# A change to a kernel

A Trainium2 kernel in raw Bass. Each change is traced through the code before it is run; then its result is given, and at the end why.

## The inputs

From the reference program:

~~~python
D_MODEL = 1024
BATCH = 1
SEQ = 128
DEPTH = 2
DEC_BATCH = 1
DEC_SEQ = 256
PAST_LEN = 128
GRID_W = 64
N_EVEN = (DEPTH + 1) // 2
N_ODD = DEPTH // 2
NORM_EPS = 1e-6
ROPE_BASE = 10000.0
HA = 4
DKA = 128
DVA = 128
GLA_CHUNK = 16
HB = 4
DKB = 128
DVB = 128
MLSTM_CHUNK = 64
HQ_C = 8
HKV_C = 2
G_C = HQ_C // HKV_C
HD_C = 64
WINDOW = 128
BAND_BLOCK = 128
H_D = 8
D_CQ = 384
D_C = 256
NOPE = 64
ROPE = 32
VD = 64
Q_BLOCK = 128
D_FF = -(-8 * D_MODEL // (3 * 256)) * 256
MIX_EVEN = HA * DVA + HB * DVB
MIX_ODD = HQ_C * HD_C + H_D * VD
EVEN_SPLITS = (HA * DKA, HA * DKA, HA * DKA, HA * DVA, HA * DVA, HB * DKB, HB * DKB, HB * DVB, HB * DVB, 4 * HB)
ODD_SPLITS = (HQ_C * HD_C, HKV_C * HD_C, HKV_C * HD_C, D_CQ, D_C, ROPE)
P_EVEN = sum(EVEN_SPLITS)
P_ODD = sum(ODD_SPLITS)
F32 = jnp.float32
kernel_name = 'hybrid_diffusion_prefix_trunk_step'
~~~

The reference program's inputs, by name, type and shape:

~~~text
x_prompt: float32 [1, 128, 1024]
x_sample: float32 [1, 256, 1024]
state_hgrn: float32 [1, 1, 2, 4, 128, 128]
state_mlstm_c: float32 [1, 1, 2, 4, 128, 128]
state_mlstm_n: float32 [1, 1, 2, 4, 128]
state_mlstm_m: float32 [1, 1, 2, 4]
cache_swa_k: float32 [1, 1, 128, 2, 64]
cache_swa_v: float32 [1, 1, 128, 2, 64]
cache_mla_ckv: float32 [1, 1, 128, 256]
cache_mla_krope: float32 [1, 1, 128, 32]
c: float32 [1, 1024]
c_ctx: float32 [1024]
w_in_even: float32 [1, 1024, 4624]
hgrn_lower_bounds: float32 [2, 2, 512]
hgrn_norm_g: float32 [1, 128]
mlstm_gate_bias: float32 [1, 4, 4]
mlstm_norm_g: float32 [1, 128]
w_out_even: float32 [1, 1024, 1024]
w_in_odd: float32 [1, 1024, 1440]
swa_sink: float32 [1, 8]
mla_q_norm_g: float32 [1, 384]
mla_w_uq: float32 [1, 384, 768]
mla_kv_norm_g: float32 [1, 256]
mla_w_uk: float32 [1, 256, 512]
mla_w_uv: float32 [1, 256, 512]
w_out_odd: float32 [1, 1024, 1024]
ada_w: float32 [2, 1024, 6144]
ada_b: float32 [2, 6144]
norm1_g: float32 [2, 1024]
norm2_g: float32 [2, 1024]
ffn_w1: float32 [2, 1024, 2816]
ffn_w3: float32 [2, 1024, 2816]
ffn_w2: float32 [2, 2816, 1024]
final_norm_g: float32 [1024]
~~~

## The kernel

This version passes the check below. Parts that the changes do not touch are left out, as marked.

~~~python
from contextlib import ExitStack
import numpy as np
import concourse.bass as bass
from concourse import mybir
F32 = mybir.dt.float32
F32R = mybir.dt.float32r
I32 = mybir.dt.int32
ALU = mybir.AluOpType
ACT = mybir.ActivationFunctionType
AX = mybir.AxisListType
P = 128
D = 1024
DT = D // P
TC = 128
TL = 256
T = TC + TL
NCH = T // P
H = 4
FF = 2816
FT = FF // P
WE = 4624
WO = 1440
EPS = 1e-6
HS = 8
TK = T + P
BIG = 1e30
TURN_LAG, VALUE_LAG = 3, 4
PR = TURN_LAG + 1
LEVELS = [0, 1, 2, 4, 8, 16, 32, 64]
ROWS = {}
# ... lines 31 to 36 left out
NROWS = _n
CONSTS = {}
# ... lines 39 to 43 left out
NCONST = _n
# ... lines 45 to 48 left out
NALL = _n
def shape_constants():
    out = np.zeros((P, NALL), np.float32)
    def put(name, value):
        a, k = CONSTS[name]
        out[:value.shape[0], a:a + k] = value.reshape(value.shape[0], k)
    put("ident", np.eye(P, dtype=np.float32))
    put("ones", np.ones((P, P), np.float32))
    put("strips", np.tile(np.eye(32, 2, dtype=np.float32), (4, 1)))
    pos = np.arange(TL)
    rows, cols = (pos // 64).astype(np.float32), (pos % 64).astype(np.float32)
    for name, d, n in (("swa", 64, 2), ("mla", 32, 4)):
# ... lines 61 to 73 left out
        put(name + "_cos", np.tile(cos, (n, 1)))
        put(name + "_sin", np.tile(sin, (n, 1)))
# ... lines 76 to 86 left out
    rep[96:] = np.tile(np.eye(32, dtype=np.float32), (1, 4))
    put("rep", rep)
    return out
ADA_PLACES = {"start": 4, "norm0": 1, "hgrn_norm": 1, "mlstm": 4, "mlstm_norm": 1, "norm1": 1, "ffn0": 10,
              "norm2": 1, "norm3": 1}
assert sum(ADA_PLACES.values()) == 24
VADA, VADA_UP = 2 * ADA_PLACES["ffn0"], 12
VADA_AT_UP = {3 + 3 * n // 2: n for n in range(VADA_UP)}
VADA_AT_DOWN = {n: VADA_UP + n for n in range(VADA - VADA_UP)}
def ada_pairs(place):
    at = 0
    for name, n in ADA_PLACES.items():
        if name == place:
            return range(at, at + n)
        at += n
    raise KeyError(place)
def plan_units():
    units = []
    add = lambda name, n, kt, cols, first=0: units.extend((name, first + i, kt, cols) for i in range(n))
    def ada(place):
        units.extend((f"ada{p // 12}", 2 * (p % 12) + i, DT, 256) for p in ada_pairs(place) for i in range(2))
# ... lines 108 to 134 left out
def build(nc, I, O):
    units = plan_units()
    RAW, SPLIT = 3, 2
# ... lines 138 to 143 left out
    with ctx:
        def sb(name, shape, dt=F32):
            return ctx.enter_context(nc.sbuf_tensor(name, shape, dt))
        def sem(name):
            return ctx.enter_context(nc.semaphore(name))
        X = sb("X", [P, DT, T])
# ... lines 150 to 156 left out
        ada_b_col = sb("ada_b_col", [P, 96])
        cond = sb("cond", [P, DT, 32])
        ada_row = sb("ada_row", [P, 2, 512])
        mod = sb("mod", [P, 2, 48, 2])
# ... lines 161 to 174 left out
        def overlay(tensors):
            with ExitStack() as phase:
                return [phase.enter_context(nc.sbuf_tensor(n, s, dt)) for n, s, dt in tensors]
        xtok, vec_rows, ada_rows = overlay([
            ("xtok", [P, NCH, D], F32), ("vec_rows", [P, P], F32), ("ada_rows", [96, P], F32)])
        HB = [P, H, T]
# ... lines 181 to 187 left out
            ("ckvf", [P, 2, T], F32), ("cq_hi", [P, 3, T], F32R), ("cq_lo", [P, 3, T], F32R),
            ("ckv_hi", [P, 2, TK], F32R), ("ckv_lo", [P, 2, TK], F32R), ("kr4", [P, TK], F32),
            ("qn", [P, 4, T], F32), ("qr", [P, 2, T], F32), ("kn", [P, 4, TK], F32), ("vm", [P, 4, 512], F32),
            ("krr", [P, T], F32), ("rt", [P, 2, TL], F32), ("pr", [P, PR, 512], F32), ("pT", [P, 2, 512], F32),
            ("cin_k", [P, P], F32), ("cin_c", [P, 256], F32), ("cin_r", [P, 4, 32], F32),
            ("out_k", [P, P], F32), ("out_c", [P, 256], F32), ("out_r", [P, 32], F32), ("st", [P, PR, 5, 4], F32)])
        u_hi, u_lo, sa, uf, vada_sum, vada_raw = overlay([
            ("u_hi", [P, FT, T], F32R), ("u_lo", [P, FT, T], F32R), ("sa", [P, 2, T], F32), ("uf", [P, 2, T], F32),
            ("vada_sum", [P, 4, 2, 256], F32), ("vada_raw", [P, 2, 2048], F32)])
        def cst(name):
            a, k = CONSTS[name]
            return const[:, a:a + k] if a < NCONST else const_odd[:, a - NCONST:a - NCONST + k]
        ident, ones = cst("ident"), cst("ones")
        flat = lambda t: t[:].rearrange("p a b -> p (a b)")
        kt4 = [flat(kf)[:, 0:512], flat(kf)[:, 512:1024], flat(kf)[:, 1024:1536], flat(q)[:, 1024:1536]]
# ... lines 203 to 212 left out
        G = gates[:, 0:48].rearrange("p (c j) -> p c j", c=NCH)
        LF = gates[:, 64:88].rearrange("p (c d h) -> p c d h", c=NCH, d=2)
        LE = gates[:, 96:120].rearrange("p (c d h) -> p c d h", c=NCH, d=2)
        GB = gates[:, 128:176].rearrange("p (c k h) -> p c k h", c=NCH, k=4)
        m_out = gates[0:4, 176:178]
        n_out = flat(SI)[0:1, 512:1536].rearrange("p (d h k) -> p d h k", d=2, h=H)
        QK = flat(kf)[:, 0:1280].rearrange("p (b n) -> p b n", b=2)
# ... lines 220 to 227 left out
        bank = [ctx.enter_context(nc.psum_tensor(f"bank{i}", [P, 512], F32)) for i in range(8)]
        class Ring:
            def __init__(self, name, banks):
                self.name, self.banks, self.n, self.at = name, banks, len(banks), {}
                self.done = sem(name + "_filled")
                self.free = [sem(f"{name}{b}_read") for b in banks]
            def fill(self, pe, key):
                m = self.at[key] = len(self.at)
                if m >= self.n:
                    pe.wait_ge(self.free[m % self.n], m // self.n)
                return bank[self.banks[m % self.n]]
            def filled(self, eng, key):
                eng.wait_ge(self.done, self.at[key] + 1)
                return bank[self.banks[self.at[key] % self.n]]
            def read(self, key):
                return self.free[self.at[key] % self.n]
            def was_read(self, eng, key):
                eng.wait_ge(self.read(key), self.at[key] // self.n + 1)
        dense = Ring("dense", [0, 1, 2])
        adas = Ring("ada", [3, 4])
        misc = Ring("misc", [5, 6, 7])
        pvs = Ring("pv", [4])
        S = {}
        def signal(*names):
            for n in names:
                S[n] = sem(n)
        signal("raw_in0", "raw_in1", "raw_in2", "hi_ready", "lo_ready", "half_used")
        signal("cond_clear", "const_in", "c_in", "rest_in", "rows_in", "adab_in", "small_in", "m0_in", "x_in", "state_in", "c0_in", "cache_in", "odd_in")
        signal("bounds_exp", "vada_part", "vada_ready")
        signal("sq_ready", "rstd_ready", "ht_ready", "hhi_ready", "h_ready")
        signal("uhi_ready", "u_ready")
        signal("pe_own", "dve_own", "act_own")
        signal("bounds_ready", "level_ready", "kfin_ready", "qi_ready",
               "s_out")
        signal("gates_log", "gates_ready", "gates_abs", "rows_m", "rows_done", "A_ready", "k_in_ready", "h_done", "m_sent", "c_sent")
# ... lines 263 to 273 left out
        vada_in = [sem("vada_in0"), sem("vada_in1")]
        raw_in = [S["raw_in0"], S["raw_in1"], S["raw_in2"]]
        first_vada = ada_pairs("ffn0")[0]
# ... lines 277 to 279 left out
        def mix_part(h, tile):
            kind, part, j = tile
            base = 0 if kind == "swa" else 4
            return h[:, base + 2 * j:base + 2 * j + 2, 0:P] if part == "ctx" else h[:, base + j, P:T]
        def mix_bank(bk, tile):
            return bk[:, 0:2 * P].rearrange("p (j t) -> p j t", j=2) if tile[1] == "ctx" else bk[:, 0:2 * P]
        marks = {}
        def mark(mm, key):
            marks[key] = len(marks) + 1
            mm.then_inc(S["half_used"], 1)
# ... lines 290 to 298 left out
                        job_tile.append((kind, "lat", j))
        ends = [(n == 0 or job_tile[n - 1] != job_tile[n], n == len(jobs) - 1 or job_tile[n + 1] != job_tile[n])
                for n in range(len(jobs))]
        def pv_at(n, h):
            kind, heads, t, _, _ = jobs[n]
            return (h - heads[0]) // 2 * P if t == 0 else (t - 1) * P
        vada_at_up = {3 * q + 6: q for q in range(VADA_UP // 2)}
        vada_at_down = {min(2 * q + 2, DT - 1): VADA_UP // 2 + q for q in range((VADA - VADA_UP) // 2)}
        starts = []
        for n, (kind, heads, t, _, _) in enumerate(jobs):
            starts.append({(i, 0) for i in range(2)} if t == 0 else ({(0, 0)} if t == 1 else set()))
        @block.tensor
        def _(pe):
            def raw_unit(u):
                pe.wait_ge(raw_in[u % RAW], raw_need[u])
                return raw[u % RAW][:, 0:2048].rearrange("p (k n) -> p k n", k=DT)
            def weight(u, kt, k, c, n=P):
                at = units[u][3] * k + c
                return w_hi[split_index[u] % SPLIT][:, at:at + n], w_lo[split_index[u] % SPLIT][:, at:at + n]
            def three(out, terms, first=True, last=True):
                for j, (s_hi, s_lo, m_hi, m_lo) in enumerate(terms):
                    pe.matmul(out, s_hi, m_hi, start=first and j == 0, stop=False)
                    pe.matmul(out, s_hi, m_lo, start=False, stop=False)
                    mm = pe.matmul(out, s_lo, m_hi, start=False, stop=last and j == len(terms) - 1)
                return mm
            def unit_ready(u):
                pe.wait_ge(S["lo_ready"], split_index[u] + 1)
            def features(key, u, c, k_tiles=DT, x=(h_hi, h_lo), n=T):
                out = dense.fill(pe, key)[:, 0:n]
                unit_ready(u)
                three(out, [(*weight(u, k_tiles, k, c), x[0][:, k, 0:n], x[1][:, k, 0:n]) for k in range(k_tiles)])\
                    .then_inc(dense.done, 1)
                release[u] = (dense.done, dense.at[key] + 1)
            def first_features(keys, u, ready):
                outs = [dense.fill(pe, key)[:, 0:T] for key in keys]
                unit_ready(u)
                for k in range(DT):
                    pe.wait_ge(S["h_ready"], ready + k + 1)
                    for i, out in enumerate(outs):
                        mm = three(out, [(*weight(u, DT, k, i * P), h_hi[:, k, :], h_lo[:, k, :])], k == 0, k == DT - 1)
                        if k == DT - 1:
                            mm.then_inc(dense.done, 1)
                release[u] = (dense.done, dense.at[keys[1]] + 1)
            def tokens(key, u, c, n, chunk, k_tiles=DT, x=(h_hi, h_lo), out=None, more=False, last=True):
                bk = dense.fill(pe, key) if out is None else out[0]
                at = 0 if out is None else out[1]
# ... lines 345 to 358 left out
            def turn(ring, key, parts):
                bk = ring.fill(pe, key)
                for at, src in parts:
                    rows, cols = src.shape
                    tr = pe.transpose(bk[0:cols, at:at + rows], src, const[0:rows, 0:rows])
                tr.then_inc(ring.done, 1)
            def vada_columns(q):
                out = adas.fill(pe, ("vada", q))
                pe.wait_ge(S["vada_ready"], 2 * q + 2)
                for j in range(4):
                    for c in range(2):
                        part = vada_sum[:, (2 * q + j // 2) % 4, c, j % 2 * P:j % 2 * P + P]
                        mm = pe.matmul(out[:, 2 * j + c:2 * j + c + 1], part, ones[:, 0:1],
                                       start=j == 0 and c == 0, stop=True, skip_group_check=True)
                mm.then_inc(adas.done, 1)
            def strips(out, i, w):
                for k in range(DT):
                    g = k % 4
                    mm = pe.matmul(out[32 * g:32 * g + 32, 256 * i:256 * i + 256], cond[:, k, :], w[:, k, :],
                                   start=i == 0 and k < 4, stop=k >= 4, skip_group_check=True)
                return mm
            columns_made = [0]
            def columns_to(end):
                while columns_made[0] < end:
                    p = columns_made[0]
                    out = adas.fill(pe, ("mod", p))
                    adas.was_read(pe, ("ada", p))
                    for j in range(4):
                        mm = pe.matmul(out[:, 2 * j:2 * j + 2], ada_row[:, p % 2, j * P:j * P + P], cst("strips"),
                                       start=j == 0, stop=True, skip_group_check=True)
                    mm.then_inc(adas.done, 1)
                    columns_made[0] += 1
            def modulation(place, pairs=None, between=None):
                for p in (ada_pairs(place) if pairs is None else pairs):
                    out = adas.fill(pe, ("ada", p))
                    for i in range(2):
                        u = number[(f"ada{p // 12}", 2 * (p % 12) + i)]
                        mm = strips(out, i, raw_unit(u))
                        if i == 0:
                            mark(mm, ("ada", p))
                            release[u] = (S["half_used"], marks[("ada", p)])
                            if between is not None:
                                between()
                                between = None
                    mm.then_inc(adas.done, 1)
                    release[u] = (adas.done, adas.at[("ada", p)] + 1)
                    columns_to(p)
            def stat(n):
                out = misc.fill(pe, ("stat", n))
                for i in range(2):
                    pe.wait_ge(S["sq_ready"], 2 * n + i + 1)
                    mm = pe.matmul(out[:, 0:T], ones, sq[:, i, :], start=i == 0, stop=i == 1)
                mm.then_inc(misc.done, 1)
            def out_projection(l, ready):
                first_features([("out", l, m) for m in range(2)], number[(f"out{l}", 0)], ready)
                for m in range(2, DT):
                    features(("out", l, m), number[(f"out{l}", m // 2)], m % 2 * P)
            def ffn(l, ready):
                first_features([("gate", l, 0), ("up", l, 0)], number[(f"up{l}", 0)], ready)
                for f in range(1, FT):
                    u = number[(f"up{l}", f)]
                    features(("gate", l, f), u, 0)
                    features(("up", l, f), u, P)
                    if f == 1:
                        columns_to(first_vada if l == 0 else 24)
                    if l == 0 and f in vada_at_up:
                        vada_columns(vada_at_up[f])
                for m in range(DT):
                    out = dense.fill(pe, ("down", l, m))[:, 0:T]
                    for half in range(2):
                        u = number[(f"down{l}", 2 * m + half)]
                        unit_ready(u)
                        for k in range(11):
                            f = 11 * half + k
                            if m == 0:
                                pe.wait_ge(S["u_ready"], FT * l + f + 1)
                            mm = three(out, [(*weight(u, 11, k, 0), u_hi[:, f, :], u_lo[:, f, :])],
                                       f == 0, f == FT - 1)
                        if half == 0:
                            mark(mm, ("half", l, m))
                            release[u] = (S["half_used"], marks[("half", l, m)])
                    mm.then_inc(dense.done, 1)
                    release[u] = (dense.done, dense.at[("down", l, m)] + 1)
                    if l == 0 and m in vada_at_down:
                        vada_columns(vada_at_down[m])
            pe.wait_ge(S["const_in"], 16)
            pe.wait_ge(S["c_in"], 32)
            turn(misc, "cond", [(0, vec_rows[0:2 * DT, :])])
            misc.was_read(pe, "cond")
            modulation("start", range(0, 1))
            pe.wait_ge(S["x_in"], 32)
# ... lines 450 to 458 left out
            out = misc.fill(pe, "rowb")
            pe.matmul(out[:, 0:32], ones[0:1, :], row_in[:, :], start=True, stop=True).then_inc(misc.done, 1)
            modulation("start", range(1, 3))
            stat(0)
# ... lines 463 to 469 left out
            def level(i):
                pe.wait_ge(S["level_ready"], i + 1)
                for c in range(NCH):
                    out = misc.fill(pe, ("level", i, c))
                    for h in range(H):
                        mm = pe.matmul(out[:, h * P:(h + 1) * P], Kd[:, h, c * P:(c + 1) * P],
                                       Qd[:, h, c * P:(c + 1) * P], start=h == 0, stop=h == H - 1,
                                       skip_group_check=True)
                    mm.then_inc(misc.done, 1)
# ... lines 479 to 554 left out
            def mix_norm(kind, n0, place, squares):
                pairs = ada_pairs(place)
                for h in range(H):
                    modulation(place, pairs[h:h + 1])
                    pe.wait_ge(S["mo_sq"], n0 + h + 1)
                    out = misc.fill(pe, (kind, h))
                    pe.matmul(out[:, 0:T], ones, squares[:, h, :], start=True, stop=True).then_inc(misc.done, 1)
            mix_norm("hg_norm", 0, "hgrn_norm", hg_sq)
            def qk(h):
                bk = dense.fill(pe, ("qk", h))
                blocks = [(0, 0), (1, 1), (1, 2), (2, 2)]
                for i, (s, t) in enumerate(blocks):
                    mm = pe.matmul(bk[:, i * P:(i + 1) * P], km[:, h, s * P:(s + 1) * P], qm[:, h, t * P:(t + 1) * P],
                                   start=i == 0, stop=i == 3, skip_group_check=True)
                mm.then_inc(dense.done, 1)
                bk = dense.fill(pe, ("qk10", h))
                pe.matmul(bk[:, 0:P], km[:, h, 2 * P:3 * P], qm[:, h, P:2 * P], start=True, stop=True)\
                    .then_inc(dense.done, 1)
            def decays(j):
# ... lines 574 to 577 left out
                M = row_M[:, d, :]
# ... lines 579 to 587 left out
            def sums(j):
# ... lines 589 to 619 left out
                pe.matmul(bk[0:1, P:2 * P], Ew[:, j % 2, at:at + 1], k_tok[:, h * P:(h + 1) * P],
                          start=False, stop=True, skip_group_check=True).then_inc(misc.done, 1)
            qk(0)
            pe.wait_ge(S["rows_done"], 2)
# ... lines 624 to 630 left out
                sums(j)
                modulation("mlstm", ada_pairs("mlstm")[j:j + 1])
            mix_norm("ml_norm", 4, "mlstm_norm", ml_sq)
            out_projection(0, 8)
            modulation("norm1", between=lambda: stat(1))
            ffn(0, 16)
            columns_made[0] = first_vada + VADA // 2
            modulation("norm2", between=lambda: stat(2))
            in1 = lambda i: number[("in1", i)]
            first_features([("qc", 0), ("qc", 1)], in1(0), 24)
            for j in range(2, 4):
                features(("qc", j), in1(1), j % 2 * P)
            features(("kc",), in1(2), 0)
# ... lines 644 to 648 left out
            def rotate(key, matrix, src):
                out = misc.fill(pe, key)
                pe.matmul(out[:, 0:TL], matrix, src, start=True, stop=True).then_inc(misc.done, 1)
# ... lines 652 to 656 left out
            def norm_of(key, k_tiles, n0):
                out = misc.fill(pe, key)
                for k in range(k_tiles):
                    pe.wait_ge(S["cq_sq"], n0 + k + 1)
                    mm = pe.matmul(out[:, 0:T], ones, sq[:, k % 2, :], start=k == 0, stop=k == k_tiles - 1)
                    if k < k_tiles - 1:
                        mark(mm, (key, k))
                mm.then_inc(misc.done, 1)
# ... lines 665 to 734 left out
            def turned(n, job):
                kind, heads, t, k0, nk = job
                pe.wait_ge(S["p_ready"], n + 1)
                w = len(heads) * nk
                turn(misc, ("pT", n), [(i * P, pr[:, n % PR, i * P:(i + 1) * P]) for i in range(w // P)])
# ... lines 740 to 826 left out
        def _(pool):
            for s, u in enumerate(split_units):
                n = units[u][2] * units[u][3]
                pool.wait_ge(S["hi_ready"], s + 1)
                pool.tensor_tensor(w_lo[s % SPLIT][:, 0:n], raw[u % RAW][:, 0:n],
                                   w_hi[s % SPLIT][:, 0:n].bitcast(F32), ALU.subtract).then_inc(S["lo_ready"], 1)
        @block.scalar
        def _(act):
            own = [0]
            split_at = [0]
            def step(ins):
                own[0] += 1
                ins.then_inc(S["act_own"], 1)
                act.wait_ge(S["act_own"], own[0])
            def split_to(end):
                while split_at[0] < min(end, len(split_units)):
                    s = split_at[0]
                    u = split_units[s]
                    n = units[u][2] * units[u][3]
                    act.wait_ge(raw_in[u % RAW], raw_need[u])
                    if s >= SPLIT:
                        act.wait_ge(*release[split_units[s - SPLIT]])
                    act.activation(w_hi[s % SPLIT][:, 0:n], raw[u % RAW][:, 0:n], ACT.Copy)\
                        .then_inc(S["hi_ready"], 1)
                    split_at[0] += 1
            def ahead(name, i, last=None):
                s = split_index[number[(name, i)]]
                split_to(min(s + SPLIT, last if last is not None else s + SPLIT))
            def end_of(name, n):
                return split_index[number[(name, n - 1)]] + 1
            def evacuate(ring, key, dst, src, func=ACT.Copy, **kw):
                bk = ring.filled(act, key)
                act.activation(dst, src(bk), func, **kw).then_inc(ring.read(key), 1)
            def square(src, i):
                act.activation(sq[:, i % 2, :], src, ACT.Square).then_inc(S["cq_sq"], 1)
            def norm(n, base):
                act.activation(table_col[:, :], eps_col[:, :], ACT.Ln)
                bk = misc.filled(act, ("stat", n))
                act.activation(rstd[:, 0, :], bk[:, 0:T], ACT.Ln, bias=eps_col[:, :], scale=1.0 / D)\
                    .then_inc(misc.read(("stat", n)), 1)
                misc.was_read(act, ("stat", n))
                act.activation(rstd[:, 0, :], rstd[:, 0, :], ACT.Exp, scale=-0.5).then_inc(S["rstd_ready"], 1)
                if n == 0:
                    split_to(SPLIT)
                if n < 4:
                    l, k = n // 2, 3 * (n % 2)
                    for m in range(DT):
                        act.wait_ge(S["ht_ready"], base + m + 1)
                        for c, a, b in ((1, 0, TC), (0, TC, T)):
                            ins = act.activation(h_hi[:, m, a:b], ht[:, m % 2, a:b], ACT.Identity,
                                                 bias=mod[:, l, 8 * k + m, c:c + 1])
                        ins.then_inc(S["hhi_ready"], 1)
            def out_projection(l, n):
                for m in range(DT):
                    ahead(f"out{l}", m // 2, end_of(f"up{l}", FT))
                split_to(split_index[number[(f"up{l}", 0)]] + SPLIT)
            def fetch_vada(step_key):
                if step_key in fetch_at:
                    n = fetch_at[step_key]
                    if n >= 2:
                        act.wait_ge(S["vada_ready"], n - 1)
                    p = first_vada + n // 2
                    at = 256 * (2 * (p % 12) + n % 2)
                    act.dma_start(vada_raw[:, n % 2, :].rearrange("p (k n) -> p k n", k=DT),
                                  I["ada_w"][p // 12].rearrange("(k p) n -> p k n", p=P)[:, :, at:at + 256])\
                        .then_inc(vada_in[n % 2], 16)
            def ffn(l, n):
                end = end_of(f"up{l}", FT)
                for f in range(FT):
                    ahead(f"up{l}", f)
                    if l == 0:
                        fetch_vada(("up", f))
                    bk = dense.filled(act, ("gate", l, f))
                    if f >= 2:
                        dense.was_read(act, ("up", l, f - 2))
                    act.activation(sa[:, f % 2, :], bk[:, 0:T], ACT.Silu).then_inc(dense.read(("gate", l, f)), 1)
                    dense.was_read(act, ("up", l, f))
                    act.activation(u_hi[:, f, :], uf[:, f % 2, :], ACT.Copy).then_inc(S["uhi_ready"], 1)
                for m in range(DT):
                    if l == 0:
                        fetch_vada(("down", m))
                    split_to(split_index[number[(f"down{l}", 2 * m + 1)]] + SPLIT)
                split_to(end_of(f"down{l}", 16) + SPLIT)
            def load_rows(name):
                at, k = ROWS[name]
                a = I[name]
                src = {1: lambda: a.rearrange("(r e) -> r e", e=P),
                       2: lambda: a.rearrange("n (r e) -> (n r) e", e=P),
                       3: lambda: a.rearrange("n d (r e) -> (n d r) e", e=P),
                       5: lambda: a.rearrange("b n d h e -> (b n d h) e")}[len(a.shape)]()
                act.dma_start(vec_rows[at:at + k, :], src)\
                    .then_inc(S["c_in" if name in ("c", "c_ctx") else "rows_in"], 16)
# ... lines 919 to 922 left out
            act.activation(cond[:, :, 0:2], bk[:, 0:2 * DT].rearrange("p (c k) -> p k c", c=2), ACT.Silu)\
                .then_inc(misc.read("cond"), 1)
            for name in list(ROWS)[2:]:
                load_rows(name)
# ... lines 927 to 935 left out
            act.wait_ge(S["bounds_ready"], 1)
            act.activation(bound_exp[:, 0:2, :], bound_exp[:, 0:2, :], ACT.Exp).then_inc(S["bounds_exp"], 1)
            split_to(1)
            norm(0, 0)
# ... lines 940 to 987 left out
            def head_rms(kind, src, squares):
                for h in range(H):
                    act.activation(squares[:, h, :], src[:, h, :], ACT.Square).then_inc(S["mo_sq"], 1)
                for h in range(H):
                    bk = misc.filled(act, (kind, h))
                    act.activation(squares[:, h, :], bk[:, 0:T], ACT.Ln, bias=eps_col[:, :], scale=1.0 / P)\
                        .then_inc(misc.read((kind, h)), 1)
                for h in range(H):
                    misc.was_read(act, (kind, h))
                    act.activation(squares[:, h, :], squares[:, h, :], ACT.Exp, scale=-0.5)\
                        .then_inc(S["mo_rstd"], 1)
            def head_high(h, base):
                act.wait_ge(S["ht_ready"], base + h + 1)
                act.activation(h_hi[:, base - 8 + h, :], ht[:, h % 2, :], ACT.Copy).then_inc(S["hhi_ready"], 1)
# ... lines 1002 to 1011 left out
            def take_qk(h):
                if h >= 2:
                    act.wait_ge(S["A_ready"], 2 * (h - 1))
                evacuate(dense, ("qk", h), QK[:, h % 2, 0:512], lambda b: b[:, :])
                evacuate(dense, ("qk10", h), QK[:, h % 2, 512:640], lambda b: b[:, 0:P])
            def decays(j):
                h, d = j // 2, j % 2
                bk = dense.filled(act, ("M", j))
                if j >= 2:
                    act.wait_ge(S["k_in_ready"], j - 1)
                    misc.filled(act, ("C", j - 2))
                cuts = (0, P, T, 512) if d == 0 else (0, P, 2 * P, 512)
                for c in range(NCH):
                    e = act.activation(Ew[:, j % 2, cuts[c]:cuts[c + 1]], bk[:, cuts[c]:cuts[c + 1]], ACT.Exp,
                                       scale=-1.0, bias=GB[:, c, d, h:h + 1])
                e.then_inc(dense.read(("M", j)), 1)
# ... lines 1028 to 1055 left out
            act.wait_ge(S["c_sent"], 32)
            ffn(0, 2)
            cache = [(cin_k[:], I["cache_swa_k"].rearrange("b n t h e -> (b n t) (h e)")),
                     (vt[:, 3, :], I["cache_swa_v"].rearrange("b n t h e -> (b n t) (h e)")),
                     (cin_c[:], I["cache_mla_ckv"].rearrange("b n t e -> (b n t) e"))]
            cache += [(cin_r[:, i, :], I["cache_mla_krope"].rearrange("b n t e -> (b n t) e")) for i in range(4)]
            adas.filled(act, ("vada", VADA // 2 - 1))
            act.dma_start(const_odd[:, :], I["shape_constants"][:, NCONST:NALL]).then_inc(S["odd_in"], 16)
            for dst, src in cache:
                act.dma_start(dst, src).then_inc(S["cache_in"], 16)
            norm(2, 24)
            end = end_of("uv", 2)
            for j in range(4):
# ... lines 1069 to 1174 left out
        def _(dve):
# ... lines 1176 to 1178 left out
            def step(ins):
                own[0] += 1
                ins.then_inc(S["dve_own"], 1)
                dve.wait_ge(S["dve_own"], own[0])
            biases_made = [0]
            def biases_to(end):
                while biases_made[0] < end:
                    p = biases_made[0]
                    l, t = p // 12, 4 * (p % 12)
                    bk = adas.filled(dve, ("mod", p))
                    dve.tensor_tensor(mod[:, l, t:t + 4, :], bk[:, 0:8].rearrange("p (j c) -> p j c", c=2),
                                      ada_b_col[:, 48 * l + t:48 * l + t + 4].unsqueeze(2).to_broadcast([P, 4, 2]),
                                      ALU.add).then_inc(adas.read(("mod", p)), 1)
                    adas.was_read(dve, ("mod", p))
                    biases_made[0] += 1
            def modulation(place, pairs=None):
                for p in (ada_pairs(place) if pairs is None else pairs):
                    bk = adas.filled(dve, ("ada", p))
                    if ("mod", p - 2) in adas.at:
                        adas.filled(dve, ("mod", p - 2))
                    dve.tensor_copy(ada_row[:, p % 2, :], bk[:, :]).then_inc(adas.read(("ada", p)), 1)
                    biases_to(p)
            def gains(n):
                l, k = n // 2, 1 + 3 * (n % 2)
                step(dve.tensor_scalar(gain[:, n], mod[:, l, 8 * k:8 * k + 8, :], 1.0, None, ALU.add))
                g = vec[:, ROWS[f"norm{n % 2 + 1}_g"][0] + 8 * l:][:, 0:8]
                step(dve.tensor_tensor(gain[:, n], gain[:, n], g.unsqueeze(2).to_broadcast([P, 8, 2]), ALU.mult))
            def norm(n, base, place):
                l, k = n // 2, 3 * (n % 2)
                def low(m):
                    dve.wait_ge(S["hhi_ready"], base + m + 1)
                    for c, a, b in ((1, 0, TC), (0, TC, T)):
                        ins = dve.scalar_tensor_tensor(h_lo[:, m, a:b], ht[:, m % 2, a:b], mod[:, l, 8 * k + m, c:c + 1],
                                                       h_hi[:, m, a:b].bitcast(F32), ALU.add, ALU.subtract)
                    ins.then_inc(S["h_ready"], 1)
                gains(n)
                dve.wait_ge(S["rstd_ready"], n + 1)
                for m in range(DT):
                    if m >= 2:
                        dve.wait_ge(S["h_ready"], base + m - 1)
                    for c, a, b in ((1, 0, TC), (0, TC, T)):
                        ins = dve.scalar_tensor_tensor(ht[:, m % 2, a:b], X[:, m, a:b], gain[:, n, m, c:c + 1],
                                                       rstd[:, 0, a:b], ALU.mult, ALU.mult)
                    ins.then_inc(S["ht_ready"], 1)
                    if m:
                        low(m - 1)
                    modulation(place, ada_pairs(place)[m:m + 1])
                low(DT - 1)
            def add_squares(n, m):
                if m == 0:
                    step(dve.tensor_tensor(sq[:, 0, :], X[:, 0, :], X[:, 0, :], ALU.mult))
                elif m < DT - 1:
                    step(dve.tensor_tensor(sq[:, 1, :], X[:, m, :], X[:, m, :], ALU.mult))
                    ins = dve.tensor_tensor(sq[:, 0, :], sq[:, 0, :], sq[:, 1, :], ALU.add)
                    if m < DT - 2:
                        step(ins)
                    else:
                        ins.then_inc(S["sq_ready"], 1)
                        dve.wait_ge(S["sq_ready"], 2 * n + 1)
                else:
                    dve.tensor_tensor(sq[:, 1, :], X[:, m, :], X[:, m, :], ALU.mult).then_inc(S["sq_ready"], 1)
            def residual(key, n, l, m, k):
                bk = dense.filled(dve, key)
                for c, a, b in ((1, 0, TC), (0, TC, T)):
                    ins = dve.scalar_tensor_tensor(X[:, m, a:b], bk[:, a:b], mod[:, l, 8 * k + m, c:c + 1],
                                                   X[:, m, a:b], ALU.mult, ALU.add)
                ins.then_inc(dense.read(key), 1)
                dense.was_read(dve, key)
                add_squares(n, m)
            def vada_product(n):
                w = vada_raw[:, n % 2, :].rearrange("p (k n) -> p k n", k=DT)
                dve.wait_ge(vada_in[n % 2], 16 * (n // 2 + 1))
                if n >= 4:
                    adas.filled(dve, ("vada", (n - 4) // 2))
                for k in range(DT):
                    for c in range(2):
                        total = vada_sum[:, n % 4, c, :]
                        done = 2 * DT * n + 2 * k + c
                        if k == 0:
                            dve.tensor_scalar(total, w[:, k, :], cond[:, k, c:c + 1], None, ALU.mult)\
                                .then_inc(S["vada_part"], 1)
                        else:
                            dve.wait_ge(S["vada_part"], done - 1)
                            ins = dve.scalar_tensor_tensor(total, w[:, k, :], cond[:, k, c:c + 1], total,
                                                           ALU.mult, ALU.add)
                            ins.then_inc(S["vada_part"], 1)
                dve.wait_ge(S["vada_part"], 2 * DT * (n + 1))
                dve.engine_nop().then_inc(S["vada_ready"], 1)
            def vada_bias(q):
                p = first_vada + q
                l, t = p // 12, 4 * (p % 12)
                bk = adas.filled(dve, ("vada", q))
                dve.tensor_tensor(mod[:, l, t:t + 4, :], bk[:, 0:8].rearrange("p (j c) -> p j c", c=2),
                                  ada_b_col[:, 48 * l + t:48 * l + t + 4].unsqueeze(2).to_broadcast([P, 4, 2]),
                                  ALU.add).then_inc(adas.read(("vada", q)), 1)
                adas.was_read(dve, ("vada", q))
            def ffn(l):
                def low_u(f):
                    dve.wait_ge(S["uhi_ready"], FT * l + f + 1)
                    dve.tensor_tensor(u_lo[:, f, :], uf[:, f % 2, :], u_hi[:, f, :].bitcast(F32), ALU.subtract)\
                        .then_inc(S["u_ready"], 1)
                for f in range(FT):
                    dense.was_read(dve, ("gate", l, f))
                    bk = dense.filled(dve, ("up", l, f))
                    if f >= 2:
                        dve.wait_ge(S["u_ready"], FT * l + f - 1)
                    dve.tensor_tensor(uf[:, f % 2, :], sa[:, f % 2, :], bk[:, 0:T], ALU.mult)\
                        .then_inc(dense.read(("up", l, f)), 1)
                    if f:
                        low_u(f - 1)
                    if l == 1 and f == 1:
                        biases_to(24)
                    if l == 0:
                        if f == 1:
                            biases_to(first_vada)
                        if f in VADA_AT_UP:
                            vada_product(VADA_AT_UP[f])
                        if f in vada_at_up:
                            vada_bias(vada_at_up[f])
                low_u(FT - 1)
                for m in range(DT):
                    if l == 0:
                        vada_product(VADA_AT_DOWN[m])
                    residual(("down", l, m), 2 * l + 2, l, m, 5)
                    if l == 0 and m in vada_at_down:
                        vada_bias(vada_at_down[m])
            dve.memset(eps_col[:, :], EPS).then_inc(S["dve_own"], 1)
            own[0] += 1
            dve.memset(cond[:, :, :], 0.0).then_inc(S["cond_clear"], 1)
            modulation("start", range(0, 1))
            for c in range(NCH):
                for g in range(2):
# ... lines 1311 to 1315 left out
            bk = misc.filled(dve, "ada_b")
            dve.tensor_copy(ada_b_col[:, :], bk[:, 0:96]).then_inc(misc.read("ada_b"), 1)
            bk = misc.filled(dve, "rowb")
            dve.tensor_copy(rowb[:, :], bk[:, 0:32]).then_inc(misc.read("rowb"), 1)
# ... lines 1320 to 1328 left out
            dve.tensor_tensor(bound_exp[:, 1, :], b1, bound_exp[:, 2, :], ALU.subtract).then_inc(S["bounds_ready"], 1)
            dve.wait_ge(S["bounds_exp"], 1)
            step(dve.tensor_tensor(bound_exp[:, 2, :], bound_exp[:, 0, :], bound_exp[:, 1, :], ALU.add))
            step(dve.reciprocal(bound_exp[:, 2, :], bound_exp[:, 2, :]))
# ... lines 1333 to 1346 left out
            def gate_step(i):
                G5 = G.rearrange("p c (d k h) -> p c d k h", d=2, k=2)
                if i == 1:
# ... lines 1350 to 1353 left out
                    dense.was_read(dve, "gates")
                    dve.engine_nop().then_inc(S["gates_ready"], 1)
                    step(dve.tensor_scalar(LF, G5[:, :, :, 1, :], 0.0, None, ALU.min))
                elif i == 2:
# ... lines 1358 to 1385 left out
            for i, L in enumerate(LEVELS):
# ... lines 1387 to 1391 left out
                else:
# ... lines 1393 to 1395 left out
                    A, B = 0, 1
# ... lines 1397 to 1446 left out
            def head_out(h, src, gate, g, squares, n0, base):
                dve.wait_ge(S["mo_rstd"], n0 + h + 1)
                dve.tensor_tensor(src[:, h, :], src[:, h, :], squares[:, h, :], ALU.mult).then_inc(S["mo_t"], 1)
                dve.wait_ge(S["mo_t"], n0 + h + 1)
                if h >= 2:
                    dve.wait_ge(S["h_ready"], base + h - 1)
                dve.scalar_tensor_tensor(ht[:, h % 2, :], src[:, h, :], g, gate[:, h, :], ALU.mult, ALU.mult)\
                    .then_inc(S["ht_ready"], 1)
            def head_low(h, base):
                dve.wait_ge(S["hhi_ready"], base + h + 1)
                dve.tensor_tensor(h_lo[:, base - 8 + h, :], ht[:, h % 2, :],
                                  h_hi[:, base - 8 + h, :].bitcast(F32), ALU.subtract).then_inc(S["h_ready"], 1)
            dve.wait_ge(S["s_out"], 16)
            def weights(j):
# ... lines 1461 to 1468 left out
                else:
                    dve.tensor_tensor(A[:, 0:2 * P], E[:, 0:2 * P], qk[:, 0:2 * P], ALU.mult)
                    ins = dve.tensor_tensor(A[:, 2 * P:], E[:, 2 * P:], qk[:, 3 * P:5 * P], ALU.mult)
                ins.then_inc(S["A_ready"], 1)
                bk = misc.filled(dve, ("ss", j))
                dve.tensor_tensor(qs[j % 2], qm[:, h, P:T], bk[:, 0:TL], ALU.mult).then_inc(misc.read(("ss", j)), 1)
# ... lines 1475 to 1482 left out
            for j in range(2 * H):
# ... lines 1484 to 1494 left out
                if d == 0:
                    dve.engine_nop().then_inc(S["h_done"], 1)
                else:
                    dve.tensor_tensor(hm[:, h, :], hm[:, h, :], hf, ALU.add).then_inc(S["h_done"], 1)
# ... lines 1499 to 1512 left out
            dense.was_read(dve, ("out", 0, 7))
            norm(1, 16, "norm1")
            dve.wait_ge(S["s_out"], 16)
            dve.wait_ge(S["m_sent"], 16)
            dve.wait_ge(S["c_sent"], 32)
            ffn(0)
            biases_made[0] = first_vada + VADA // 2
            norm(2, 24, "norm2")
            def rope(i):
                x = (qc[:, i, P:T] if i < 4 else kT[:, P:T] if i == 4 else kr4[:, P:T] if i == 5
                     else qr[:, i - 6, P:T])
                kind = "swa" if i < 5 else "mla"
                if i == 4:
                    dense.was_read(dve, ("kc",))
                bk = misc.filled(dve, ("rot", i))
                dve.tensor_tensor(rt[:, 0, :], x, cst(kind + "_cos"), ALU.mult)
                dve.tensor_tensor(rt[:, 1, :], bk[:, 0:TL], cst(kind + "_sin"), ALU.mult)\
                    .then_inc(misc.read(("rot", i)), 1)
                misc.was_read(dve, ("rot", i))
                dve.tensor_tensor(x, rt[:, 0, :], rt[:, 1, :], ALU.add).then_inc(S["roped"], 1)
                dve.wait_ge(S["roped"], i + 1)
# ... lines 1534 to 1606 left out
_INS = ["x_prompt", "x_sample", "state_hgrn", "state_mlstm_c", "state_mlstm_n", "state_mlstm_m",
# ... lines 1608 to 1611 left out
_OUTS = [(1, TC, D), (1, TL, D), (1, 1, 2, H, P, P), (1, 1, 2, H, P, P), (1, 1, 2, H, P), (1, 1, 2, H),
         (1, 1, TC, 2, 64), (1, 1, TC, 2, 64), (1, 1, TC, 256), (1, 1, TC, 32)]
def kernel(**inputs):
# ... lines 1615 to 1617 left out
    arrays, I, O = {}, {}, []
    for name in _INS + ["shape_constants"]:
        a = np.ascontiguousarray(inputs[name] if name in inputs else shape_constants())
        arrays[f"in_{name}"] = a
        I[name] = nc.dram_tensor(f"in_{name}", a.shape, mybir.dt.from_np(a.dtype), kind="ExternalInput").ap()
    for i, shape in enumerate(_OUTS):
        O.append(nc.dram_tensor(f"out_{i}", shape, F32, kind="ExternalOutput").ap())
# ... lines 1625 to 1628 left out
~~~

## The check

Each version is built for the chip and then run in the instruction-level simulator with its race detector on. The run must end, and the outputs must be finite and agree with the reference within bounds. A version can fail by a data race, a semaphore race, a deadlock, NaN or inf, wrong values, a read of memory that it has not written, or a refusal by the build. The simulator fills memory that was never written with NaN and refuses most reads of bytes that still belong to an earlier tile. The race detector takes semaphore waits and drains, with what follows from them, as order. Queue order serves between TensorE's matmuls and transposes, except in the row-tile case below; on another engine it does not order a compute instruction's write after an earlier compute instruction's read, whatever the distance. It also counts as data races, when nothing orders them, two engines on one PSUM bank and 32-partition quadrant, reads included; two matmuls from different row tiles of one tiling mode into one bank and quadrant; and two Pool instructions in which different Q7 cores both read or both write the same 16 partitions, the cores being counted from each operand's start partition. A wait on an engine's compute instruction covers its earlier compute instructions. Most reads of SBUF or PSUM bytes last written under another tensor's name are refused, padding included.

## Change 1, to the kernel above

~~~diff
--- before.py
+++ after.py
@@ -191,9 +191,9 @@
             ("krr", [P, T], F32), ("rt", [P, 2, TL], F32), ("pr", [P, PR, 512], F32), ("pT", [P, 2, 512], F32),
             ("cin_k", [P, P], F32), ("cin_c", [P, 256], F32), ("cin_r", [P, 4, 32], F32),
             ("out_k", [P, P], F32), ("out_c", [P, 256], F32), ("out_r", [P, 32], F32), ("st", [P, PR, 5, 4], F32)])
-        u_hi, u_lo, sa, uf, vada_sum, vada_raw = overlay([
+        u_hi, u_lo, sa, uf, vada_raw = overlay([
             ("u_hi", [P, FT, T], F32R), ("u_lo", [P, FT, T], F32R), ("sa", [P, 2, T], F32), ("uf", [P, 2, T], F32),
-            ("vada_sum", [P, 4, 2, 256], F32), ("vada_raw", [P, 2, 2048], F32)])
+            ("vada_raw", [P, 2, 2048], F32)])
         def cst(name):
             a, k = CONSTS[name]
             return const[:, a:a + k] if a < NCONST else const_odd[:, a - NCONST:a - NCONST + k]
@@ -253,7 +253,7 @@
                 S[n] = sem(n)
         signal("raw_in0", "raw_in1", "raw_in2", "hi_ready", "lo_ready", "half_used")
         signal("cond_clear", "const_in", "c_in", "rest_in", "rows_in", "adab_in", "small_in", "m0_in", "x_in", "state_in", "c0_in", "cache_in", "odd_in")
-        signal("bounds_exp", "vada_part", "vada_ready")
+        signal("bounds_exp", "vada_half")
         signal("sq_ready", "rstd_ready", "ht_ready", "hhi_ready", "h_ready")
         signal("uhi_ready", "u_ready")
         signal("pe_own", "dve_own", "act_own")
@@ -302,7 +302,7 @@
         def pv_at(n, h):
             kind, heads, t, _, _ = jobs[n]
             return (h - heads[0]) // 2 * P if t == 0 else (t - 1) * P
-        vada_at_up = {3 * q + 6: q for q in range(VADA_UP // 2)}
+        vada_at_up = {3 * q + 5: q for q in range(VADA_UP // 2)}
         vada_at_down = {min(2 * q + 2, DT - 1): VADA_UP // 2 + q for q in range((VADA - VADA_UP) // 2)}
         starts = []
         for n, (kind, heads, t, _, _) in enumerate(jobs):
@@ -362,15 +362,17 @@
                     rows, cols = src.shape
                     tr = pe.transpose(bk[0:cols, at:at + rows], src, const[0:rows, 0:rows])
                 tr.then_inc(ring.done, 1)
-            def vada_columns(q):
-                out = adas.fill(pe, ("vada", q))
-                pe.wait_ge(S["vada_ready"], 2 * q + 2)
-                for j in range(4):
-                    for c in range(2):
-                        part = vada_sum[:, (2 * q + j // 2) % 4, c, j % 2 * P:j % 2 * P + P]
-                        mm = pe.matmul(out[:, 2 * j + c:2 * j + c + 1], part, ones[:, 0:1],
-                                       start=j == 0 and c == 0, stop=True, skip_group_check=True)
-                mm.then_inc(adas.done, 1)
+            def vada_half(n):
+                p = first_vada + n // 2
+                if n % 2 == 0:
+                    vada_out[0] = adas.fill(pe, ("ada", p))
+                pe.wait_ge(vada_in[n % 2], 16 * (n // 2 + 1))
+                mm = strips(vada_out[0], n % 2, vada_raw[:, n % 2, :].rearrange("p (k n) -> p k n", k=DT))
+                if n % 2:
+                    mm.then_inc(adas.done, 1)
+                else:
+                    mm.then_inc(S["vada_half"], 1)
+            vada_out = [None]
             def strips(out, i, w):
                 for k in range(DT):
                     g = k % 4
@@ -419,10 +421,12 @@
                     u = number[(f"up{l}", f)]
                     features(("gate", l, f), u, 0)
                     features(("up", l, f), u, P)
+                    if l == 0 and f in VADA_AT_UP:
+                        vada_half(VADA_AT_UP[f])
                     if f == 1:
                         columns_to(first_vada if l == 0 else 24)
                     if l == 0 and f in vada_at_up:
-                        vada_columns(vada_at_up[f])
+                        columns_to(first_vada + vada_at_up[f] + 1)
                 for m in range(DT):
                     out = dense.fill(pe, ("down", l, m))[:, 0:T]
                     for half in range(2):
@@ -439,8 +443,12 @@
                             release[u] = (S["half_used"], marks[("half", l, m)])
                     mm.then_inc(dense.done, 1)
                     release[u] = (dense.done, dense.at[("down", l, m)] + 1)
-                    if l == 0 and m in vada_at_down:
-                        vada_columns(vada_at_down[m])
+                    if l == 0 and m in vada_at_down and m < DT - 1:
+                        columns_to(first_vada + vada_at_down[m] + 1)
+                    if l == 0:
+                        vada_half(VADA_AT_DOWN[m])
+                    if l == 0 and m == DT - 1:
+                        columns_to(first_vada + vada_at_down[m] + 1)
             pe.wait_ge(S["const_in"], 16)
             pe.wait_ge(S["c_in"], 32)
             turn(misc, "cond", [(0, vec_rows[0:2 * DT, :])])
@@ -634,7 +642,6 @@
             out_projection(0, 8)
             modulation("norm1", between=lambda: stat(1))
             ffn(0, 16)
-            columns_made[0] = first_vada + VADA // 2
             modulation("norm2", between=lambda: stat(2))
             in1 = lambda i: number[("in1", i)]
             first_features([("qc", 0), ("qc", 1)], in1(0), 24)
@@ -883,9 +890,11 @@
             def fetch_vada(step_key):
                 if step_key in fetch_at:
                     n = fetch_at[step_key]
-                    if n >= 2:
-                        act.wait_ge(S["vada_ready"], n - 1)
                     p = first_vada + n // 2
+                    if n >= 2 and n % 2:
+                        adas.filled(act, ("ada", p - 1))
+                    elif n >= 2:
+                        act.wait_ge(S["vada_half"], n // 2)
                     at = 256 * (2 * (p % 12) + n % 2)
                     act.dma_start(vada_raw[:, n % 2, :].rearrange("p (k n) -> p k n", k=DT),
                                   I["ada_w"][p // 12].rearrange("(k p) n -> p k n", p=P)[:, :, at:at + 256])\
@@ -1059,7 +1068,7 @@
                      (vt[:, 3, :], I["cache_swa_v"].rearrange("b n t h e -> (b n t) (h e)")),
                      (cin_c[:], I["cache_mla_ckv"].rearrange("b n t e -> (b n t) e"))]
             cache += [(cin_r[:, i, :], I["cache_mla_krope"].rearrange("b n t e -> (b n t) e")) for i in range(4)]
-            adas.filled(act, ("vada", VADA // 2 - 1))
+            adas.filled(act, ("ada", first_vada + VADA // 2 - 1))
             act.dma_start(const_odd[:, :], I["shape_constants"][:, NCONST:NALL]).then_inc(S["odd_in"], 16)
             for dst, src in cache:
                 act.dma_start(dst, src).then_inc(S["cache_in"], 16)
@@ -1245,33 +1254,6 @@
                 ins.then_inc(dense.read(key), 1)
                 dense.was_read(dve, key)
                 add_squares(n, m)
-            def vada_product(n):
-                w = vada_raw[:, n % 2, :].rearrange("p (k n) -> p k n", k=DT)
-                dve.wait_ge(vada_in[n % 2], 16 * (n // 2 + 1))
-                if n >= 4:
-                    adas.filled(dve, ("vada", (n - 4) // 2))
-                for k in range(DT):
-                    for c in range(2):
-                        total = vada_sum[:, n % 4, c, :]
-                        done = 2 * DT * n + 2 * k + c
-                        if k == 0:
-                            dve.tensor_scalar(total, w[:, k, :], cond[:, k, c:c + 1], None, ALU.mult)\
-                                .then_inc(S["vada_part"], 1)
-                        else:
-                            dve.wait_ge(S["vada_part"], done - 1)
-                            ins = dve.scalar_tensor_tensor(total, w[:, k, :], cond[:, k, c:c + 1], total,
-                                                           ALU.mult, ALU.add)
-                            ins.then_inc(S["vada_part"], 1)
-                dve.wait_ge(S["vada_part"], 2 * DT * (n + 1))
-                dve.engine_nop().then_inc(S["vada_ready"], 1)
-            def vada_bias(q):
-                p = first_vada + q
-                l, t = p // 12, 4 * (p % 12)
-                bk = adas.filled(dve, ("vada", q))
-                dve.tensor_tensor(mod[:, l, t:t + 4, :], bk[:, 0:8].rearrange("p (j c) -> p j c", c=2),
-                                  ada_b_col[:, 48 * l + t:48 * l + t + 4].unsqueeze(2).to_broadcast([P, 4, 2]),
-                                  ALU.add).then_inc(adas.read(("vada", q)), 1)
-                adas.was_read(dve, ("vada", q))
             def ffn(l):
                 def low_u(f):
                     dve.wait_ge(S["uhi_ready"], FT * l + f + 1)
@@ -1286,22 +1268,22 @@
                         .then_inc(dense.read(("up", l, f)), 1)
                     if f:
                         low_u(f - 1)
-                    if l == 1 and f == 1:
-                        biases_to(24)
                     if l == 0:
-                        if f == 1:
-                            biases_to(first_vada)
-                        if f in VADA_AT_UP:
-                            vada_product(VADA_AT_UP[f])
+                        if f in VADA_AT_UP and VADA_AT_UP[f] % 2:
+                            p = first_vada + VADA_AT_UP[f] // 2
+                            modulation("ffn0", range(p, p + 1))
                         if f in vada_at_up:
-                            vada_bias(vada_at_up[f])
+                            biases_to(first_vada + vada_at_up[f] + 1)
+                    if f == 1:
+                        biases_to(first_vada if l == 0 else 24)
                 low_u(FT - 1)
                 for m in range(DT):
-                    if l == 0:
-                        vada_product(VADA_AT_DOWN[m])
                     residual(("down", l, m), 2 * l + 2, l, m, 5)
+                    if l == 0 and VADA_AT_DOWN[m] % 2:
+                        p = first_vada + VADA_AT_DOWN[m] // 2
+                        modulation("ffn0", range(p, p + 1))
                     if l == 0 and m in vada_at_down:
-                        vada_bias(vada_at_down[m])
+                        biases_to(first_vada + vada_at_down[m] + 1)
             dve.memset(eps_col[:, :], EPS).then_inc(S["dve_own"], 1)
             own[0] += 1
             dve.memset(cond[:, :, :], 0.0).then_inc(S["cond_clear"], 1)
@@ -1516,7 +1498,6 @@
             dve.wait_ge(S["m_sent"], 16)
             dve.wait_ge(S["c_sent"], 32)
             ffn(0)
-            biases_made[0] = first_vada + VADA // 2
             norm(2, 24, "norm2")
             def rope(i):
                 x = (qc[:, i, P:T] if i < 4 else kT[:, P:T] if i == 4 else kr4[:, P:T] if i == 5
~~~

### Trace

1. The diff, hunk by hunk.
- Overlay: `vada_sum` (4·2·256·4 = 8192 B per partition) goes, and `vada_raw` slides down.
- Signals: `vada_part` and `vada_ready` become `vada_half`.
- `vada_at_up` becomes 3q+5.
- PE: `vada_columns` becomes `vada_half(n)`, which runs `strips` on `vada_raw` into an `adas` bank (3 or 4).
- PE `ffn`: halves are issued at `VADA_AT_UP`/`VADA_AT_DOWN`, and `columns_to` replaces the old columns.
- The two overrides `columns_made[0] = ...` and `biases_made[0] = ...` go.
- ACT `fetch_vada`: waits become `adas.filled(("ada", p-1))` or `vada_half`. The key waited on before `const_odd` changes.
- DVE: `vada_product` and `vada_bias` go. `modulation("ffn0", ...)` and `biases_to` come in.

2. Numbers. The place counts 4,1,1,4,1,1 put `ffn0` at pairs 12..21, so `first_vada` = 12 and `VADA` = 20. `VADA_AT_UP` is {3:0, 4:1, 6:2, 7:3, 9:4, 10:5, ..., 18:10, 19:11}. `VADA_AT_DOWN` is {0:12, ..., 7:19}. New `vada_at_up` is {5:0, 8:1, 11:2, 14:3, 17:4, 20:5}, and `vada_at_down` is {2:6, 4:7, 6:8, 7:9}.

3. Fills of `adas` on PE. Up to `norm1` there are ada 0..11 and mod 0..10, which are fills 0..22. At f=1, `columns_to(12)` makes mod 11, fill 23, bank 4. f=3: ada 12 is fill 24, bank 3, half 0. f=4: half 1 and `adas.done`. f=5: `columns_to(13)` makes mod 12, fill 25, bank 4. f=6/7: ada 13, fill 26. f=8: mod 13, fill 27. f=18/19: ada 17; f=20: `columns_to(18)` makes mod 17. Down m=0,1: ada 18. m=2: mod 18, then half 14 opens ada 19. m=4: mod 19; m=6: mod 20, then half 18 opens ada 21. m=7: half 19, then `columns_to(22)` makes mod 21, fill 43. No other fill falls between the halves of one pair. `columns_made` ends at 22, the value that the removed override set.

4. Can a fill wait for ever? Fill 24 needs mod 10 (fill 22) read, which DVE does in `norm(1)` through `biases_to(11)`. Fill 25 needs fill 23 read, done by `biases_to(12)` at DVE f=1. Moving that line below the l==0 block is harmless because f=1 is in neither map. mod 12 also waits for ada 12 to be read, which DVE does at f=4 after half 1, itself issued by PE in step 4. Fill 26 needs fill 24 read at f=4; fill 27 needs fill 25 read at f=5. The middle trips repeat this, with no wait pointing forward.

5. DVE order. f=4 (n=1): `modulation("ffn0", range(12,13))` copies ada 12 to `ada_row[:, 0]`, after `filled(("mod", 10))`, the previous reader of that slot. Its `biases_to(12)` does nothing. f=5: `biases_to(13)` reads mod 12. Last trips: m=6 `biases_to(21)`; m=7 `residual`, then modulation of 21, then `biases_to(22)`. PE at m=7 issues half 19 before mod 21, so the two orders agree. `biases_made` ends at 22.

6. Accumulation in `strips`. With i=0, `start=i == 0 and k < 4` clears the bank in each of four quadrants; columns 0..255 are written. Half 1 comes a step later with no start, on columns 256..511, whose bits are clear, so it overwrites and then accumulates. The Trainium skill on PSUM says `first_mm` clears the whole bank in the quadrants written and a flagless matmul overwrites a clear bit. The dense matmuls in between use banks 0..2. Operands: `cond[:, k, :]` and an F32 view `[P, 8, 256]` of `vada_raw`, the same shapes as `raw_unit`. Legal.

7. Same columns as before? The fetch takes `at = 256 * (2 * (p % 12) + n % 2)`, so half n%2 goes to bank columns 256·(n%2), as the unit numbering `2 * (p % 12) + i` does. Then four slices of 128 make t..t+3. The bias add is the `mod` form of the removed one. The values agree.

8. Reuse of `vada_raw`. Fetch n odd waits for ada p-1, finished by half n-2. Fetch n even waits `vada_half >= n//2`; halves 0,2,..,n-2 make exactly n/2 increments. n=2 waits 1, n=18 waits 9, n=19 waits for ada 20. Each slot has its own `vada_in`, and a second DMA cannot start before PE has consumed the first, so PE's `16 * (n // 2 + 1)` is unambiguous. PE matmuls complete in order, so these increments cover all eight reads.

9. Could ACT's new wait close a cycle? The definition of `fetch_at` is in the lines left out (277-279). In the up part, the old product n-2 at step g followed ACT's own Silu of step g, so a working fetch must already sit later than g; then half n-2, right after the features of g, is reachable. In the down part the old product stood before `residual`, while half 12+m now comes after the down m matmuls, which need unit 2m+1 split. ACT splits unit 2m+1 after its fetch of step m. A fetch of n=14+m at step m would therefore hang; one at step m+1 would not, because step m's `split_to` covers unit 2m+1. A rule common to both parts would have to be at least one step later because of the up part, but the line is unseen. This remains an open risk.

10. The moved bytes. `u_hi` and `u_lo` take 33792 B each, `sa` and `uf` 3072 each: 73728. `vada_raw` moves from 81920 to 73728 within the overlay. Bytes 73728..81920 were first written by DVE at f=3, after `s_out`, `m_sent` and `c_sent`; now an ACT DMA writes them. ACT has waited for `c_sent` and, in `norm(1)`, for `ht_ready` from DVE. DVE posts that after `was_read(("out", 0, 7))`, hence after all mixer work of PE and DVE, and after DVE's earlier `s_out` wait. Only `m_sent` is not shown on ACT's path; it matters only if `gates` lies in those 8 KiB, and its declaration is left out.

11. After ffn(0). `adas.filled(act, ("ada", 21))` follows half 19, issued after the down 7 matmuls, so reads of `u_hi`, `u_lo` and `vada_raw` have ended before the cache DMAs. mod 21 may still run then, but reads `ada_row` and `strips`; `strips` served mod 0 long before `const_odd` is loaded, so it lies in `const`. ada 22 is fill 44, bank 3, the same parity as before (fill 34), so the sharing of bank 4 with `pvs` keeps its pattern. DVE reads mod 21 before `norm(2)`, whose `h_ready` PE awaits.

12. Leftover names: `vada_out` is bound before its first call, and `strips` and `columns_to` are closures. No printed line still uses `vada_sum`, `vada_part` or `vada_ready`.

13. Weighing. No fault follows from the printed lines. The riskiest new access is PE's read of `vada_raw` against its refill, closed by `act.wait_ge(S["vada_half"], n // 2)` and `adas.filled(act, ("ada", p - 1))`. What remains is the unseen `fetch_at` (a hang in the down part) and, less likely, the slid address of `vada_raw`. The forecast is a pass.

Verdict before the run: it passes the check (chance of passing: 75 in 100).

### Result

The version passed the check. It also gave the right result on a Trainium2 chip.

## Why change 1 passed

A near version failed with a data race:

~~~text
RaceCondition: Single-core race (core 0)
WRITE(vada_raw) without proper synchronization with prior op WRITE(vada_raw) that updates vada_in1 to 128, but this WRITE only waited on vada_in1 >= 112. Both are SDMA packets (numbered per (queue, engine) ring, over the whole run, in the order their producers registered them): prior is packets on HWDGE queue of Activation (qActDynamicHW) engines 0,1,2,3,4,5,6,7,8,9,10,11,12,13,14,15 (#38 on engine 0); current is packets on HWDGE queue of Activation (qActDynamicHW) engines 0,1,2,3,4,5,6,7,8,9,10,11,12,13,14,15 (#40 on engine 0): same ring (engine 0), but no packet from #38 up to (not including [cut]
[cut]
~~~

From that version to this one:

~~~diff
--- before.py
+++ after.py
@@ -444,7 +444,9 @@
                     mm.then_inc(dense.done, 1)
                     release[u] = (dense.done, dense.at[("down", l, m)] + 1)
+                    if l == 0 and m in vada_at_down and m < DT - 1:
+                        columns_to(first_vada + vada_at_down[m] + 1)
                     if l == 0:
                         vada_half(VADA_AT_DOWN[m])
-                    if l == 0 and m in vada_at_down:
+                    if l == 0 and m == DT - 1:
                         columns_to(first_vada + vada_at_down[m] + 1)
             pe.wait_ge(S["const_in"], 16)
~~~

The easiest place to break is ACT's refill of `vada_raw` for odd n, guarded by `adas.filled(act, ("ada", p - 1))`. That wait is a bare count: `eng.wait_ge(self.done, self.at[key] + 1)`, with `at` numbered at fill time. It means "this bank is filled" only if fills finish in the order they are opened. That rule comes from the code.

`vada_half` opens a fill at an even half and increments `adas.done` only at the odd half, one step later. So no `columns_to` fill may fall between the two. Here, at down step m=2, `columns_to` makes mod 18 (fill 37) before `vada_half(14)` opens ada 19 (fill 38). The wait for 39 is then met only by half 15. In the up part `3 * q + 5` puts each `columns_to` in the step after an odd half, where no half runs.

In the near version `vada_half(14)` came first: ada 19 was fill 37, mod 18 fill 38. Mod 18's increment brought `done` to 38, the very count awaited for ada 19, before half 15 had run. PE had then only waited `vada_in1` to 112 (n=13). Fetch 17, the next write of that slot, could then overwrite fetch 15, whose completion takes `vada_in1` to 128 (the eighth odd fetch, 16 each). The message shows exactly this pair of values.

The trace in hindsight. The forecast was right. Step 3 holds the deciding fact, "No other fill falls between the halves of one pair", and step 8 relies on it with "Fetch n odd waits for ada p-1, finished by half n-2". Neither says that the count is trustworthy only because fills complete in opening order, so the real hazard was closed without being named. Step 9 rested on the left-out definition of `fetch_at`; the pass settles that no hang arises. Step 10's doubt about `m_sent` rested on an unprinted declaration; the simulator's detector found no race there, and the chip run gave the right result.

To carry over. When a change splits a ring fill into two parts with one completion increment at the end, check that no other fill of that ring is opened and completed between the parts, because a wait on a shared count is met by whichever increment comes.
